# A change to a kernel

A Trainium2 kernel in raw Bass. Each change is traced through the code before it is run; then its result is given, and at the end why.

## The inputs

From the reference program:

~~~python
D_MODEL = 1024
BATCH = 1
SEQ = 1024
DEPTH = 1
DEC_BATCH = 1
DEC_SEQ = 32
PAST_LEN = 256
CHUNK = 64
Q_BLOCK = 128
EPS = 1e-6
DA_HEADS = 4
DA_DK = 64
DA_DV = 2 * DA_DK
DA_QK = DA_HEADS * 2 * DA_DK
DA_WIDTH = DA_HEADS * DA_DV
GLA_HEADS = 4
GLA_DK = 64
GLA_DV = 128
GLA_KW = GLA_HEADS * GLA_DK
GLA_VW = GLA_HEADS * GLA_DV
GLA_GATE_RANK = 16
GLA_TAU = 16.0
IN_SIZES = (DA_QK, DA_QK, DA_WIDTH, DA_WIDTH, GLA_KW, GLA_KW, GLA_VW, GLA_VW, GLA_GATE_RANK, 2 * D_MODEL)
D_IN = sum(IN_SIZES)
kernel_name = "hybrid_diffattn_gla_streaming_step"
_drawn_inputs = setup_inputs
def setup_inputs(seed: int = 0) -> dict:
    key = jax.random.key(seed)
    ks = jax.random.split(key, 20)
    f32 = jnp.float32
    nrm = lambda k, shape, s: (jax.random.normal(k, shape, f32) * s)
    return {
        "x_prompt": nrm(ks[0], (BATCH, SEQ, D_MODEL), 1.0),
        "x_sample": nrm(ks[1], (DEC_BATCH, DEC_SEQ, D_MODEL), 1.0),
        "cache_k": nrm(ks[2], (DEPTH, DEC_BATCH, PAST_LEN, DA_HEADS, 2, DA_DK), 1.0),
        "cache_v": nrm(ks[3], (DEPTH, DEC_BATCH, PAST_LEN, DA_HEADS, DA_DV), 1.0),
        "state_gla": nrm(ks[4], (DEPTH, DEC_BATCH, GLA_HEADS, GLA_DK, GLA_DV), 1.0),
        "norm_in_g": 1.0 + nrm(ks[5], (DEPTH, D_MODEL), 0.02),
        "w_in": nrm(ks[6], (DEPTH, D_MODEL, D_IN), D_MODEL ** -0.5),
        "w_alpha_up": nrm(ks[7], (DEPTH, GLA_GATE_RANK, GLA_KW), GLA_GATE_RANK ** -0.5),
        "b_alpha": nrm(ks[8], (DEPTH, GLA_KW), 0.1),
        "lambda_q1": nrm(ks[9], (DEPTH, DA_DK), 0.1),
        "lambda_k1": nrm(ks[10], (DEPTH, DA_DK), 0.1),
        "lambda_q2": nrm(ks[11], (DEPTH, DA_DK), 0.1),
        "lambda_k2": nrm(ks[12], (DEPTH, DA_DK), 0.1),
        "da_norm_g": 1.0 + nrm(ks[13], (DEPTH, DA_DV), 0.02),
        "gla_norm_g": 1.0 + nrm(ks[14], (DEPTH, GLA_DV), 0.02),
        "w_branch_a": nrm(ks[15], (DEPTH, DA_WIDTH, D_MODEL), DA_WIDTH ** -0.5),
        "w_branch_b": nrm(ks[16], (DEPTH, GLA_VW, D_MODEL), GLA_VW ** -0.5),
        "w_out": nrm(ks[17], (DEPTH, D_MODEL, D_MODEL), D_MODEL ** -0.5),
        "norm_final_g": 1.0 + nrm(ks[18], (D_MODEL,), 0.02),
    }
def setup_inputs(seed=0):
    import zlib
    import numpy as np
    out = dict(_drawn_inputs(seed))
    spreads = {}
    factors = {'lambda_q1': 31.112,
     'lambda_k1': 45.773,
     'lambda_k2': 31.752,
     'da_norm_g': 37.558,
     'gla_norm_g': 30.898,
     'norm_final_g': 8.416,
     'lambda_q2': 8.0}
    for name, (base, spread) in spreads.items():
        noise = np.random.default_rng([zlib.crc32(name.encode()), seed]).standard_normal(out[name].shape)
        drawn = base * np.exp(spread * noise) if base else spread * noise
        out[name] = __import__('jax').numpy.asarray(drawn.astype(out[name].dtype))
    for name, factor in factors.items():
        out[name] = (out[name] * factor).astype(out[name].dtype)
    return out
~~~

## The kernel

This version passes the check below. Parts that the changes do not touch are left out, as marked.

~~~python
from contextlib import ExitStack
import numpy as np
import concourse.bass as bass
from concourse import mybir
D = 1024
SEQ, DEC, PAST = 1024, 32, 256
T = SEQ + DEC
P = 128
KD_ = D // P
TT = SEQ // P
NTT = TT + 1
TH = T // 3
H = 4
DK, DV = 64, 128
GDK, GDV = 64, 128
RANK = 16
EPS = 1e-6
SCALE = DK ** -0.5
LAM_INIT = 0.8 - 0.6
NLEV = 7
NCO = 3
NFI = NLEV - NCO
MIDL = 4
KC = T + PAST
O_DQ, O_DK, O_DV, O_DG = 0, 512, 1024, 1536
O_GQ, O_GK, O_GV, O_GG = 2048, 2304, 2560, 3072
O_GA, O_MG = 3584, 3600
BIG = -1e30
DRAIN = (2, 3, 3, 2)
A_SPLITS = {0: 0, 1: 1, 3: 2, 6: 3, 8: 4, 10: 5, 11: 6, 13: 7, 15: 8, 17: 9, 19: 10}
LATE = [("b", 0), ("b", 1), ("b", 2), ("b", 3), ("a", 0), ("a", 1), ("o", 0), ("o", 1), ("a", 2), ("o", 2), ("o", 3), ("o", 4),
        ("a", 3), ("o", 5), ("o", 6), ("o", 7)]
STEPS = H * NTT
COLS = {"ga": O_GA, "gk": O_GK, "gq": O_GQ, "gv": O_GV, "gg": O_GG, "mg": O_MG,
        "dq": O_DQ, "dk": O_DK, "dv": O_DV, "dg": O_DG}
X_ORDER = """sq0 ms0 xn0 sq1 ms1 sq2 ms2 xn1 xn2 gain hi0 hi1 lo0 xt0,0 xt0,1 xt0,2 xt0,3 lo1 sq3 ms3 unit0,0,0
# ... lines 37 to 39 left out
XG = [range(3 * g, 3 * g + 3) for g in range(3)]
G_KEPT = 2 * 2 * 8 * P + NTT * 2 * GDV + 2 * T + 2 * P + 2 * NLEV * 64 + 3 * 2 * P + 2 * T + NTT * 2 * P + 2 * P + (NLEV + 2) * P + NLEV * 64 + 4 * GDV
REST = G_KEPT - (3 * T + KC + (NTT + 2) * DV + 3 * SEQ + 2 * TT * P + 3 * DV)
OSC = 2.0 ** -40
OCLAMP = 2.0 ** 60
LAM_BOUND = 2.0 ** 110
OINF = 2.0 ** 48
def ntok(i):
    return P if i < TT else DEC
def levels(n):
    return [l for l in range(NLEV) if (64 >> l) < n]
def groups(nt):
    return [range(b, min(b + 4, nt)) for b in range(0, nt, 4)]
def key_tiles(i):
    if i < TT:
        return [(P * k, P, k) for k in range(i + 1)]
    return [(0, DEC, TT), (DEC, P, TT + 1), (DEC + P, P, TT + 2)]
def cols_of(i):
    return (0, P * (i + 1)) if i < TT else (SEQ, DEC + PAST)
def phases():
    def heads(h):
        return [("dv", h), ("dq", h), ("dk", h), ("dg", h)]
    def mg(a, b):
        return [("mg", n) for n in range(a, b)]
# ... lines 64 to 71 left out
def projection_tiles():
    return [(k, i, COLS[k] + P * i) for part in phases().values() for k, i in part]
def unit_no(t, th):
    return 2 * th + t if t < 2 else 3 * t + th
def units_done(t):
    return unit_no(t, 2) + 1
# ... lines 78 to 81 left out
    def whole(kind, i):
        for th in range(3):
            unit(kind, i, th)
    def flush():
        while later:
            stages.append(later.pop(0))
# ... lines 88 to 121 left out
    def shares(units, weights):
        out, done = [], 0
        for n in range(len(weights)):
            upto = round(len(units) * sum(weights[:n + 1]) / sum(weights))
            out.append(units[done:upto])
            done = upto
        return out
# ... lines 129 to 175 left out
        def at_step(n):
            return divmod(n, NTT) if 0 <= n < STEPS else None
# ... lines 178 to 205 left out
    def load(s):
        return sum(w * len(key_tiles((s - n) % NTT)) for n, w in ((0, 2), (1, 1), (2, 2)))
# ... lines 208 to 239 left out
def branch_pieces():
    return [(h, 0, T, NTT) for h in range(H - 1)] + [(H - 1, TH * th, TH * (th + 1), -(-TH * (th + 1) // P)) for th in range(3)]
def hybrid_kernel(nc, a, o):
    F = mybir.dt.float32
    R = mybir.dt.float32r
    ALU = mybir.AluOpType
    ACT = mybir.ActivationFunctionType
    AX = mybir.AxisListType
    tiles = projection_tiles()
    stages = stage_list(tiles)
    NP_ = len(tiles)
    ft_tiles = [t for t, (k, _, _) in enumerate(tiles) if k not in ("ga", "gk", "gq", "dq", "dk")]
    ft_no = {t: n for n, t in enumerate(ft_tiles)}
    silu_no = {t: n for n, t in enumerate([t for t in ft_tiles if tiles[t][0] in ("gg", "dg")])}
    NFT = 2
# ... lines 255 to 277 left out
    def x_rows(i):
        return xp[0, P * i:P * (i + 1), :] if i < TT else xs[0, :, :]
    y_p, y_s, nk_p, nv_p, ng_p, nk_s, nv_s, ng_s = o
    tanh_dram = nc.dram_tensor("merge_tanh_scratch", (16, P, T), F, kind="Internal").ap()
    ob_dram = nc.dram_tensor("gla_branch_scratch", (P, H * T), F, kind="Internal").ap()
    ctx = ExitStack()
    with ctx:
        def sem(name):
            return ctx.enter_context(nc.semaphore(name))
        def keep(name, shape, dt=F):
            return ctx.enter_context(nc.sbuf_tensor(name, shape, dt))
# ... lines 289 to 298 left out
        FT = [keep(f"feature_stage{s}", [P, T]) for s in range(NFT)]
        inner = ExitStack()
        OAB = inner.enter_context(nc.sbuf_tensor("branch_out", [P, H, T], F))
        inner.close()
        BLA = keep("da_branch_lo", [P, H, T], R)
        stat = keep("stats", [P, 64])
        sm = keep("softmax_stats", [P, 4, 8])
        def region(build):
            inner = ExitStack()
            got = build(lambda name, shape, dt=F: inner.enter_context(nc.sbuf_tensor(name, shape, dt)))
            inner.close()
            return got
        def region_a(kind):
            inner = ExitStack()
            def al(name, shape, dt=R):
                return inner.enter_context(nc.sbuf_tensor(name, shape, dt))
            if kind == "x":
                got = (al("x_hi", [P, KD_, T]), al("x_lo", [P, KD_, T]))
            elif kind == "gla_branch":
                got = (al("mix_b", [P, KD_, T], F), al("gla_branch_hi", [P, H, T]), al("gla_branch_lo", [P, H, T]))
            else:
                got = (al("mixed_hi", [P, KD_, T]), al("w_out_hi1", [P, KD_, 512]), al("w_out_lo1", [P, KD_, 512]))
            return inner, got
# ... lines 322 to 329 left out
        g = region(lambda al: dict(
            E=[al(f"decays{s}", [P, 8, P]) for s in range(2)], QE=[al(f"q_decayed{s}", [P, 8, P]) for s in range(2)],
            GV=al("gla_v", [P, NTT, 2 * GDV]), GG=al("gla_gate", [P, 2, T]),
            KDT=[al(f"k_to_end{s}", [P, P]) for s in range(2)], ML=al("level_scores", [P, 2, NFI, 64]), KD=al("k_decayed_to_end", [P, P]), REST0=al("recurrent_pad0", [P, 2 * NCO * 64 - P]),
            KSQ=al("square_junk", [P, 2, GDV]), AT=al("gla_scores", [P, 2, P]), ON=al("gla_out", [P, 2, GDV]),
            GK=al("gla_k", [P, T]), GQ=al("gla_q", [P, T]), LA=al("log_alpha", [P, NTT, 2 * P]),
            LAH=al("log_alpha_hi", [P, P], R), LAL=al("log_alpha_lo", [P, P], R),
            GM=al("running_sums", [P, P], R), MK=al("level_masks", [P, NFI, 64]), CM=al("coarse_mask", [P, P]),
            BC=al("log_decay", [P, P]), REST=al("recurrent_pad", [P, NCO * 64 + (NLEV - 1) * P]),
            S=al("state", [P, 2, GDV]), SS=al("state_sample", [P, 2, GDV]),
            GAF=al("gate_rank", [2 * RANK, T]), GA=al("gate_rank_stacked", [6 * RANK, T], R),
            WUF=al("w_alpha", [6 * RANK, 2 * P]), WU=al("w_alpha_stacked", [6 * RANK, 2 * P], R),
            LW=al("log_alpha_work", [P, NTT * 2 * P])))
        def attention(al):
            low = dict(
                GATE=[al(f"da_gate{s}", [P, T]) for s in range(2)], Q1=al("da_q1", [P, T]), K1=al("da_k1", [P, KC]),
                V1=al("da_v1", [P, NTT + 2, DV]),
                P0=[al(f"probs0_{s}", [P, SEQ]) for s in range(2)], P1=al("probs1", [P, SEQ]),
                AT=[al(f"probsT{s}", [P, TT, P]) for s in range(2)],
                OS=al("da_out", [P, DV]), OC=al("da_out_scaled", [P, DV]), ONA=al("da_out_normed", [P, DV]))
            al("recurrent_rest", [P, REST - H * T])
            low["OBS"] = al("gla_branch_stage", [P, H, T])
            high = dict(
                Q0=al("da_q0", [P, T]), K0=al("da_k0", [P, KC]), V0=al("da_v0", [P, NTT + 2, DV]),
                CK=al("cache_k_stage", [P, 2, P]), MR=al("chunk_mask", [P, P + 64]), TM=al("tokens_stage", [P, NTT, P]))
            both = {**low, **high}
            return {**both, **{x: [both[x + "0"], both[x + "1"]] for x in "QKV"}}
        t_ = region(attention)
        GMF = g["LW"][:, 0:P]
        LW9 = g["LW"][:, :].rearrange("p (i f) -> p i f", i=NTT)
        def final_products(al):
            got = al("mixed_lo", [P, KD_, T], R), al("w_out_hi0", [P, KD_, 512], R)
            al("mix_pad", [P, TH])
            al("da_branch_pad", [P, G_KEPT - H * T - KD_ * T - KD_ * 512 - TH])
            got += (al("da_branch_hi", [P, H, T], R), al("w_out_lo0", [P, KD_, 512], R))
            al("gate_place", [P, 2 * P + P + 64 + NTT * P + T + KC + (NTT + 2) * DV - KD_ * 512])
            return got
        MXL, WOH0, BHA, WOL0 = region(final_products)
        WOH, WOL = (WOH0, WOH1), (WOL0, WOL1)
        MXS = BHA[:, :, :].rearrange("p h t -> p (h t)")[:, 0:KD_ * 2 * DEC].rearrange("p (k b t) -> p k b t", k=KD_, b=2)
        PJ = [ctx.enter_context(nc.psum_tensor(f"proj_bank{s}", [P, 512], F)) for s in range(2)]
        SC = ctx.enter_context(nc.psum_tensor("score_banks", [P, 4, 512], F))
        TB = [ctx.enter_context(nc.psum_tensor(f"turn_bank{b}", [P, 512], F)) for b in range(2)]
        s_gin = sem("norm_in_loaded")
        s_gaint = sem("norm_in_transposed")
        s_gain = sem("norm_in_gain_set")
        s_ident = sem("identity_loaded")
        s_const = sem("consts_loaded")
        s_half = sem("minus_half_set")
        s_dwork = sem("dve_chain")
        s_xload = [sem(f"x_rows_loaded{s}") for s in range(NTT)]
        s_xss = sem("x_sumsq")
        s_xms = sem("x_meansq")
        s_xrs = sem("x_rstd")
# ... lines 384 to 437 left out
        s_lam = sem("lambda_done")
        s_lame = sem("lambda_exp")
        s_obld = sem("gla_branch_loaded")
        s_bh = sem("gla_branch_hi")
        s_xldone = sem("x_lo_thirds_used")
        s_bl = sem("gla_branch_lo")
        s_ah = sem("da_branch_hi")
        s_al = sem("da_branch_lo")
        s_bunit = sem("gla_branch_product_done")
        s_bout = sem("gla_branch_product_out")
        s_tld = [sem(f"merge_tanh_loaded{s}") for s in range(3)]
        s_aunit = sem("da_branch_product_done")
        s_mixa = sem("mix_a")
        s_mix = sem("mix_done")
        s_mxh = sem("mixed_hi_written")
        s_mxl = sem("mixed_lo_written")
        s_mxs = sem("sample_stationary_set")
        s_gconst = sem("gla_consts_loaded")
        s_mrld = sem("chunk_mask_loaded")
        s_gfin = sem("final_gain_loaded")
        s_xres = [sem(f"residual_loaded{s}") for s in range(3)]
        s_y = sem("out_product_done")
        s_y2 = sem("residual_added")
        s_yss = sem("y_sumsq")
        s_yms = sem("y_meansq")
        s_yrs = sem("y_rstd")
        s_yo = sem("y_written")
        s_yst = [sem(f"y_stored{s}") for s in range(3)]
        block = ctx.enter_context(nc.Block())
        LATE_POOL = NP_ + 5
        NM = NP_ + KD_
        NW = NM + KD_
        pieces = branch_pieces()
        def filled(eng, st):
            eng.wait_ge(s_full[bank_of[st]], nth[st])
        def freed(eng, st):
            eng.wait_ge(s_free[bank_of[st]], nth[st])
        def psum3(bank, n, c):
            return bank[:, 0:n * c].rearrange("p (a b) -> p a b", a=n)
# ... lines 477 to 479 left out
        def store_y(sp, i):
            sp.wait_ge(s_yo, i + 1)
            dst = y_p[0, P * i:P * (i + 1), :] if i < TT else y_s[0, :, :]
            if i < TT:
                sp.dma_start(dst, OAB_rows[i % 3][0:ntok(i), :]).then_inc(s_yst[i % 3], 16)
                return
            for e in range(2):
                sp.wait_ge(s_yo, i + 1 + e)
                c = slice(512 * e, 512 * (e + 1))
                sp.dma_start(dst[:, c], OAB_rows[i % 3][0:ntok(i), c]).then_inc(s_yst[i % 3], 16)
        def raw_ready(eng, w):
            eng.wait_ge(s_raw[w % 2], sum(32 if NP_ <= v and LATE[v - NP_][0] != "o" else 16 for v in range(w % 2, w + 1, 2)))
        GAW = w_hi[0][:, :, :].rearrange("p k n -> p (k n)")[:, 0:KD_ * 4 * RANK].rearrange("p (k b n) -> p k b n", k=KD_, b=4)
        def halves(w):
            if w == 0:
                return GAW[:, :, 0, :], GAW[:, :, 1, :]
            kind, i = LATE[w - NP_] if w >= NP_ else ("in", w)
            if kind == "o":
                c = slice(P * (i % 4), P * (i % 4 + 1))
                return WOH[i // 4][:, :, c], WOL[i // 4][:, :, c]
            slot = i % 2 if kind == "in" else (NP_ + i) % 2
            return w_hi[slot][:, :, :], w_lo[slot][:, :, :]
# ... lines 502 to 518 left out
        def split_lo(w):
            dve_.wait_ge(s_whi, w + 1)
            nc.vector.tensor_tensor(halves(w)[1], raw[w % 2][:, :, 0:P if w else RANK], halves(w)[0].bitcast(F),
                                    ALU.subtract).then_inc(s_wlo, 1)
        def split_lo_late(w):
            pool_.wait_ge(s_whi, w + 1)
            if w == LATE_POOL:
                pool_.wait_ge(s_wlo, w)
            nc.gpsimd.tensor_tensor(halves(w)[1], raw[w % 2][:, :, :], halves(w)[0].bitcast(F),
                                    ALU.subtract).then_inc(s_wlo, 1)
        def tok(i):
            return slice(P * i, P * i + ntok(i))
        def second(ap, l, n):
            half = 64 >> l
            return ap.rearrange("p (b two w) -> p b two w", two=2, w=half)[:, 0:n // (2 * half), 1, :]
        act_, dve_, pool_ = nc.scalar, nc.vector, nc.gpsimd
        mg_slots = [ft_no[ft_at["mg", i]] % NFT for i in (14, 15)]
        gates = [t_["TM"][:, :, :].rearrange("p i f -> p (i f)")[:, 0:T], FT[mg_slots[0]][:, :], FT[mg_slots[1]][:, :]]
        def evac_parts(i, gr):
            if i < TT:
                return [(P, gr[0], gr[-1] + 1)]
            return [(DEC, 0, 1), (P, 1, 3)]
        @block.sync
        def _(sp):
# ... lines 543 to 559 left out
            def load_cache_v(h):
                sp.dma_start(t_["V"][h % 2][:, NTT:NTT + 2, :], a["cache_v"][0, 0, :, h, :]
                             .rearrange("(i p) d -> p i d", p=P)).then_inc(s_cvld, 16)
            def load_x(i):
                sp.dma_start(rows[i][0:ntok(i), :], x_rows(i)).then_inc(s_xload[i], 16)
            for i in range(3):
                load_x(i)
            sp.dma_start(ident[:, :], a["c_ident"]).then_inc(s_ident, 16)
            sp.dma_start(gin[0:KD_, 0:P], a["norm_in_g"].rearrange("l (k p) -> (l k) p", p=P)).then_inc(s_gin, 16)
            load_w(0)
# ... lines 570 to 576 left out
            sp.dma_start(norm_g[:, 1:2], a["gla_norm_g"].rearrange("l p -> p l")).then_inc(s_const, 16)
            sp.dma_start(GMF, a["c_running_sums"]).then_inc(s_gconst, 16)
            sp.dma_start(g["MK"][:, :, :], a["c_level_masks"]).then_inc(s_gconst, 16)
            sp.dma_start(g["CM"][:, :], a["c_coarse_mask"]).then_inc(s_gconst, 16)
            sp.wait_ge(s_gateset, 1)
            for r in (0, RANK, 2 * RANK, 4 * RANK):
# ... lines 583 to 585 left out
            for st in stages:
# ... lines 587 to 614 left out
                elif kind == "tokens" and st[2] == 2 and tiles[st[1]][0] != "gv":
# ... lines 616 to 621 left out
                    else:
                        dp_, ds_ = dp[0, 0, :, h, :].rearrange("(i p) d -> p i d", p=P), ds[0, 0, :, h, :]
                    rows_ = t_["TM"] if tk == "dk" else t_["V"][h % 2]
                    sp.dma_start(dp_, rows_[:, 0:TT, :]).then_inc(s_tmst, 16)
                    sp.dma_start(ds_, rows_[0:DEC, TT, :]).then_inc(s_tmst, 16)
                elif kind == "obload":
                    sp.wait_ge(s_obst, 16)
                    sp.dma_start(t_["OBS"][:, :, :].rearrange("p h t -> p (h t)"), ob_dram).then_inc(s_obld, 16)
                elif kind == "gate":
                    n = st[1]
                    if n == 0:
                        sp.wait_ge(s_tmst, 32 * 2 * H)
                        for s in range(NFT):
                            sp.wait_ge(s_mgst[s], 16 * (seen[s] - (s == mg_slots[1])))
                    elif n < 3:
                        sp.wait_ge(s_mgst[mg_slots[n - 1]], 16 * seen[mg_slots[n - 1]])
                    elif n <= KD_ + 2:
                        sp.wait_ge(s_bout, 3 * (n - 2))
                    else:
                        sp.wait_ge(s_mixa, 3 * (n - KD_ - 2))
                    sp.dma_start(gates[n % 3], tanh_dram[KD_ * (1 - n // KD_) + n % KD_, :, :]).then_inc(s_tld[n % 3], 16)
                elif kind == "cload":
                    h = st[1]
                    if h == 0:
                        sp.wait_ge(s_laset, 1)
                        sp.dma_start(t_["MR"][:, :], a["c_chunk_mask"]).then_inc(s_mrld, 16)
                    else:
                        filled(sp, ("cache", h - 1))
                    sp.dma_start(t_["CK"][:, :, :], a["cache_k"][0, 0, :, h, :, :]
                                 .rearrange("(i p) m d -> p i (m d)", p=P)).then_inc(s_ckld, 16)
                    if h == 0:
                        load_cache_v(0)
                elif kind == "vload":
                    h = st[1]
                    if h >= 2:
                        filled(sp, ("aV", h - 2, NTT - 1))
                    load_cache_v(h)
            sp.wait_ge(s_aunit, 3 * KD_)
            for i in range(2):
                sp.dma_start(OAB_rows[i][0:ntok(i), :], x_rows(i)).then_inc(s_xres[i], 16)
            sp.dma_start(G_bc, a["norm_final_g"].rearrange("(a n) -> a n", a=1)
                         .partition_broadcast(P)[:, 0, :]).then_inc(s_gfin, 16)
            for i in range(2, NTT):
                if i >= 3:
# ... lines 666 to 675 left out
        def _(act):
            def square_x(i):
                act.wait_ge(s_xload[i], 16)
                n = ntok(i)
                if i:
                    act.wait_ge(s_xss, i)
                nc.scalar.activation(FT[0][0:n, 0:D], rows[i][0:n, :], ACT.Square,
                                     accum_out=stat[0:n, i:i + 1]).then_inc(s_xss, 1)
            for st in stages:
# ... lines 685 to 689 left out
                elif kind == "xt":
                    q, k = st[1], st[2]
                    b = KD_ * q + k
                    cols = slice(P * XG[q][0], min(P * (XG[q][-1] + 1), T))
                    act.wait_ge(s_xt, b + 1)
                    if b == 0:
                        act.wait_ge(s_gain, 1)
                    nc.scalar.activation(XH[:, k, cols], SC[:, b % 4, 0:cols.stop - cols.start], ACT.Copy,
                                         scale=gain[:, k:k + 1]).then_inc(s_xh, 1)
                elif kind == "lam":
# ... lines 700 to 703 left out
                elif kind == "unit" and st[3] == 1:
                    t, th = st[1], st[2]
                    tk, i, _ = tiles[t]
                    u = unit_no(t, th)
                    cols = slice(TH * th, TH * (th + 1))
                    bank = PJ[u % 2][:, 0:TH]
                    if th == 0 and t in ft_no and ft_no[t] >= NFT:
# ... lines 711 to 745 left out
                elif kind == "gr":
                    th = st[1]
                    cols = slice(TH * th, TH * (th + 1))
                    if th == 0:
                        act.wait_ge(s_gateset, 1)
# ... lines 751 to 755 left out
                elif kind == "la":
                    LW = LW9
# ... lines 758 to 760 left out
                    act.wait_ge(s_gm, 1)
                    z8 = SC[:, :, :].rearrange("p b (i f) -> p (b i) f", f=2 * P)
                    nc.scalar.activation(LW[:, 0:TT, :], z8, ACT.Abs).then_inc(s_ab, 1)
                    nc.scalar.activation(LW[0:DEC, TT, :], turn[0:DEC, 0:2 * P], ACT.Abs).then_inc(s_ab, 1)
                elif kind == "la2":
                    LW = LW9
# ... lines 767 to 769 left out
                elif kind == "la3":
                    LW = LW9
# ... lines 772 to 793 left out
                elif kind == "gE":
# ... lines 795 to 797 left out
                    E = g["E"][k % 2]
# ... lines 799 to 840 left out
                elif kind == "aunit":
                    f, th = st[1], st[2]
                    v = 3 * f + th
                    act.wait_ge(s_mix, v + 1)
                    nc.scalar.activation(MXH[:, f, TH * th:TH * (th + 1)], SC[:, v % 4, 0:TH], ACT.Copy).then_inc(s_mxh, 1)
                elif kind == "cache":
                    h = st[1]
                    filled(act, st)
                    nc.scalar.activation(t_["K"][h % 2][:, T:KC], turn[:, 0:PAST], ACT.Copy).then_inc(free, 1)
                elif kind == "aS":
                    h, i = st[1], st[2]
# ... lines 852 to 938 left out
        def _(dve):
            chain = [0]
            def link(ins):
                chain[0] += 1
                ins.then_inc(s_dwork, 1)
                dve.wait_ge(s_dwork, chain[0])
# ... lines 945 to 951 left out
            def mean_square(i):
                n = ntok(i)
                dve.wait_ge(s_xss, i + 1)
                if i >= 2:
                    dve.wait_ge(s_xrs, i - 1)
                nc.vector.tensor_scalar(stat[0:n, 16 + i % 2:17 + i % 2], stat[0:n, i:i + 1], 1.0 / D, EPS,
                                        ALU.mult, ALU.add).then_inc(s_xms, 1)
            u_last = 3 * KD_
            def mixed_lo(v):
                f, th = divmod(v, 3)
                cols = slice(TH * th, TH * (th + 1))
                dve.wait_ge(s_mxh, v + 1)
                nc.vector.tensor_tensor(MXL[:, f, cols], SC[:, v % 4, 0:TH], MXH[:, f, cols].bitcast(F),
                                        ALU.subtract).then_inc(s_mxl, 1)
            for st in stages:
# ... lines 967 to 1009 left out
                elif kind == "la":
                    LA, LW = g["LA"], LW9
# ... lines 1012 to 1016 left out
                elif kind == "la3":
                    LA, LW = g["LA"], LW9
# ... lines 1019 to 1048 left out
                elif kind == "gE":
                    j, c = st[1], st[2]
                    k, n = NTT * j + c, ntok(c)
                    E = g["E"][k % 2]
# ... lines 1053 to 1061 left out
                    for p, (l0, l1) in enumerate(((levels(n)[0], MIDL), (MIDL, NLEV))):
# ... lines 1063 to 1065 left out
                        if p == 0:
                            nc.vector.tensor_copy(stat[:, 40 + k % 2:41 + k % 2], E[:, NLEV, n - 1:n])
                        link(nc.vector.tensor_tensor(g["QE"][k % 2][:, l0:lq, 0:n], E[:, l0:lq, 0:n],
                                                     q_now.broadcast_to([P, lq - l0, n]), ALU.mult))
                        nc.vector.tensor_tensor(E[:, l0:l1, 0:n], E[:, l0:l1, 0:n],
                                                k_now.broadcast_to([P, l1 - l0, n]), ALU.mult).then_inc(s_qk, 1)
                elif kind == "gL":
# ... lines 1073 to 1075 left out
                    L = slice(ls[0], NFI)
                    ML, AT = g["ML"], g["AT"]
                    dve.wait_ge(s_gdg, k + 1)
                    if k:
                        dve.wait_ge(s_gatt, k)
                    nc.vector.tensor_tensor(AT[0:n, :, 0:n], SC[0:n, 0:2, 0:n],
                                            g["CM"][0:n, 0:n].unsqueeze(1).broadcast_to([n, 2, n]),
                                            ALU.mult).then_inc(s_gdiag, 1)
                    dve.wait_ge(s_gl, k + 1)
                    for e in range(2 if n < P else 1):
                        if n < P:
                            link(nc.vector.tensor_tensor(
                                ML[0:n, e, L, 0:n // 2],
                                SC[0:n, 2 + e, 0:NFI * 64].rearrange("p (l t) -> p l t", l=NFI)[:, L, 0:n // 2],
                                g["MK"][0:n, L, 0:n // 2], ALU.mult))
                        else:
                            link(nc.vector.tensor_tensor(
                                ML[:, :, :, :].rearrange("p e l t -> p e (l t)"), SC[:, 2:4, 0:NFI * 64],
                                g["MK"][:, :, :].rearrange("p l t -> p (l t)").unsqueeze(1)
                                .broadcast_to([P, 2, NFI * 64]), ALU.mult))
                elif kind == "gA":
# ... lines 1097 to 1099 left out
                    ML, AT = g["ML"], g["AT"]
                    for l in ls:
# ... lines 1102 to 1105 left out
                        if l != ls[-1]:
                            link(last)
                    last.then_inc(s_gatt, 1)
                elif kind == "gO":
# ... lines 1110 to 1115 left out
                    S = g["S"] if c < TT else g["SS"]
                    bs = bank_of["gS", j, c]
                    for e in range(2):
                        r = slice(64 * e, 64 * e + 64)
                        up = TB[bs][r, GDV * e:GDV * (e + 1)]
                        if c == 0:
# ... lines 1122 to 1136 left out
                elif kind == "bsplit":
                    cols = slice(TH * st[1], TH * (st[1] + 1))
                    dve.wait_ge(s_bh, st[1] + 1)
                    nc.vector.tensor_tensor(BLB[:, :, cols], t_["OBS"][:, :, cols], BHB[:, :, cols].bitcast(F),
# ... lines 1141 to 1146 left out
                elif kind == "bunit":
                    f, th = st[1], st[2]
                    u = 3 * f + th
                    cols = slice(TH * th, TH * (th + 1))
                    dve.wait_ge(s_bunit, u + 1)
                    dve.wait_ge(s_tld[f % 3], 16 * (f // 3 + 1))
                    nc.vector.scalar_tensor_tensor(out=MB[:, f, cols], in0=gates[f % 3][:, cols], scalar=1.0, in1=PJ[u % 2][:, 0:TH],
                                                   op0=ALU.add, op1=ALU.mult).then_inc(s_bout, 1)
                elif kind == "aunit":
                    f, th = st[1], st[2]
                    v = 3 * f + th
                    cols = slice(TH * th, TH * (th + 1))
                    dve.wait_ge(s_aunit, v + 1)
                    if v == 0:
                        dve.wait_ge(s_tmst, 32 * 2 * H)
                    dve.wait_ge(s_tld[(KD_ + f) % 3], 16 * ((KD_ + f) // 3 + 1))
                    nc.vector.scalar_tensor_tensor(out=SC[:, v % 4, 0:TH], in0=gates[(KD_ + f) % 3][:, cols], scalar=1.0,
                                                   in1=SC[:, v % 4, 0:TH], op0=ALU.add, op1=ALU.mult).then_inc(s_mixa, 1)
                    dve.wait_ge(s_mixa, v + 1)
                    dve.wait_ge(s_bout, u_last)
                    nc.vector.tensor_tensor(SC[:, v % 4, 0:TH], SC[:, v % 4, 0:TH], MB[:, f, cols], ALU.add).then_inc(s_mix, 1)
                    if v:
                        mixed_lo(v - 1)
                elif kind == "aN":
                    h, i = st[1], st[2]
                    s, n = NTT * h + i, ntok(i)
                    dve.wait_ge(s_ors, s + 1)
                    if s:
                        h1, i1 = divmod(s - 1, NTT)
                        filled(dve, ("aO", h1, i1))
                    nc.vector.tensor_scalar(t_["ONA"][0:n, :], t_["OS"][0:n, :], stat[0:n, 61:62],
                                            stat[0:n, 60:61], ALU.mult, ALU.mult).then_inc(s_ona, 1)
                elif kind == "aS":
                    h, i = st[1], st[2]
                    s, n, nk = NTT * h + i, ntok(i), cols_of(i)[1]
                    mm = sm[0:n, s % 4, :]
                    for m in range(2):
                        dve.wait_ge(s_sc, 2 * s + m + 1)
                        link(nc.vector.reduce_max(mm[:, m:m + 1],
                                                  SC[0:n, 2 * m:2 * m + 2, :].rearrange("p b c -> p (b c)")[:, 0:nk],
                                                  axis=AX.X))
                        nc.vector.tensor_scalar(mm[:, 2 + m:3 + m], mm[:, m:m + 1], -SCALE, None,
                                                ALU.mult).then_inc(s_nb, 1)
                elif kind == "aC":
                    h, i = st[1], st[2]
                    s, n, nk = NTT * h + i, ntok(i), cols_of(i)[1]
                    mm = sm[0:n, s % 4, :]
                    dve.wait_ge(s_ex, 2 * (s + 1))
                    link(nc.vector.reciprocal(mm[:, 6:8], mm[:, 4:6]))
                    link(nc.vector.tensor_scalar(mm[:, 7:8], mm[:, 7:8], mm[:, 4:5], lam[0:n, 5:6],
                                                 ALU.mult, ALU.mult))
                    a0 = t_["P0"][s % 2][0:n, 0:nk]
                    nc.vector.scalar_tensor_tensor(out=a0, in0=t_["P1"][0:n, 0:nk], scalar=mm[:, 7:8],
                                                   in1=a0, op0=ALU.mult, op1=ALU.add).then_inc(s_a, 1)
                elif kind == "aV":
                    h, i = st[1], st[2]
                    s, n = NTT * h + i, ntok(i)
                    filled(dve, st)
                    if s:
                        dve.wait_ge(s_ona, s)
                        dve.wait_ge(s_oss, s)
                    nc.vector.tensor_scalar(t_["OS"][0:n, :], turn[0:n, 0:DV], sm[0:n, s % 4, 6:7], None,
                                            ALU.mult).then_inc(free, 1)
                    freed(dve, st)
                    link(nc.vector.tensor_scalar(t_["OC"][0:n, :], t_["OS"][0:n, :], OSC, OCLAMP, ALU.mult, ALU.min))
                    nc.vector.tensor_scalar(t_["OC"][0:n, :], t_["OC"][0:n, :], -OCLAMP, None,
                                            ALU.max).then_inc(s_oc, 1)
                elif kind == "aQ":
                    h, i = st[1], st[2]
                    s, n = NTT * h + i, ntok(i)
                    dve.wait_ge(s_oss, s + 1)
                    link(nc.vector.tensor_scalar(stat[0:n, 60:61], stat[0:n, 58:59], OINF, OSC, ALU.is_lt, ALU.mult))
                    nc.vector.tensor_scalar(stat[0:n, 59:60], stat[0:n, 58:59], 1.0 / DV, EPS * OSC * OSC,
                                            ALU.mult, ALU.add).then_inc(s_oms, 1)
                elif kind == "aO":
# ... lines 1222 to 1229 left out
            def final(i):
                n = ntok(i)
                dve.wait_ge(s_yrs, i + 1)
                width = D if i < TT else 512
                for c0 in range(0, D, width):
                    r = OAB_rows[i % 3][0:n, c0:c0 + width]
                    nc.vector.scalar_tensor_tensor(out=r, in0=r, scalar=stat[0:n, 34:35], in1=G_bc[0:n, c0:c0 + width],
                                                   op0=ALU.mult, op1=ALU.mult).then_inc(s_yo, 1)
# ... lines 1238 to 1241 left out
            for i in range(NTT):
                n = ntok(i)
                dve.wait_ge(s_xres[i % 3], 16 * (i // 3 + 1))
                for e in range(2):
# ... lines 1246 to 1248 left out
                    if i == TT:
                        link(nc.vector.scalar_tensor_tensor(out=r, in0=SC[n:2 * n, y % 4, :], scalar=0.5, in1=r,
                                                            op0=ALU.mult, op1=ALU.add))
                    nc.vector.scalar_tensor_tensor(out=r, in0=SC[0:n, y % 4, :], scalar=0.5, in1=r,
                                                   op0=ALU.mult, op1=ALU.add).then_inc(s_y2, 1)
                if i:
# ... lines 1255 to 1260 left out
        def _(pe):
            def three(out, wh, wl, xh, xl, first, last):
                nc.tensor.matmul(out, wh, xh, start=first, stop=False)
                nc.tensor.matmul(out, wh, xl, start=False, stop=False)
                return nc.tensor.matmul(out, wl, xh, start=False, stop=last)
            for st in stages:
                kind = st[0]
                b = bank_of.get(st, 0)
                turn, full, free = TB[b], s_full[b], s_free[b]
                def take():
                    if nth[st] > 1:
                        pe.wait_ge(free, nth[st] - 1)
# ... lines 1273 to 1276 left out
                elif kind == "xt":
# ... lines 1278 to 1282 left out
                    for e, i in enumerate(XG[q]):
                        n = ntok(i)
                        last = nc.tensor.transpose(SC[:, b % 4, P * e:P * e + n], rows[i][0:n, P * k:P * (k + 1)],
                                                   ident[0:n, 0:n])
                    last.then_inc(s_xt, 1)
                elif kind == "ulo":
# ... lines 1289 to 1293 left out
                    for k in range(KD_):
                        last = nc.tensor.matmul(PJ[u % 2][:, 0:TH], w_hi[t % 2][:, k, :], XL[:, k, TH * th:TH * (th + 1)],
                                                start=k == 0, stop=False)
                    last.then_inc(s_xldone, 1)
                elif kind == "unit":
                    t, th = st[1], st[2]
                    u = unit_no(t, th)
                    cols = slice(TH * th, TH * (th + 1))
                    bank = PJ[u % 2][:, 0:TH]
                    if st[3] == 0:
# ... lines 1304 to 1354 left out
                elif kind in ("rank", "la"):
# ... lines 1356 to 1362 left out
                    for i in XG[st[1] if kind == "rank" else 2]:
                        out = SC[:, i // 2, 2 * P * (i % 2):2 * P * (i % 2 + 1)] if i < TT else turn[0:DEC, 0:2 * P]
                        last = nc.tensor.matmul(out, g["GA"][:, tok(i)], g["WU"][:, :], start=True, stop=True)
                    if kind == "la":
                        last.then_inc(full, 1)
# ... lines 1368 to 1370 left out
                    x = t_["K"][tiles[t][1] % 2] if tiles[t][0] == "dk" else FT[ft_no[t] % NFT]
# ... lines 1372 to 1375 left out
                elif kind == "gE":
# ... lines 1377 to 1381 left out
                    take()
                    nc.tensor.matmul(turn[:, 0:n], g["LAH"][0:n, :], g["GM"][0:n, 0:n], start=True, stop=False)
                    nc.tensor.matmul(turn[:, 0:n], g["LAL"][0:n, :], g["GM"][0:n, 0:n], start=False, stop=True).then_inc(full, 1)
                elif kind == "gK":
                    k, n = NTT * st[1] + st[2], ntok(st[2])
# ... lines 1387 to 1389 left out
                elif kind == "gL":
# ... lines 1391 to 1398 left out
                    for k0, k1 in keys:
                        for e in range(2):
                            r = slice(64 * e, 64 * e + 64)
                            last = nc.tensor.matmul(SC[k0:k1, e, 0:n], g["GK"][r, P * c + k0:P * c + k1], g["GQ"][r, tok(c)],
                                                    start=True, stop=True)
                    for l in levels(n):
                        w = 64 >> l
                        for k0 in range(0, n if l < NCO else 0, 2 * w):
                            for e in range(2):
                                r = slice(64 * e, 64 * e + 64)
                                last = nc.tensor.matmul(SC[k0:k0 + w, e, k0 + w:k0 + 2 * w], g["E"][k % 2][r, l, k0:k0 + w],
                                                        g["QE"][k % 2][r, l, k0 + w:k0 + 2 * w], start=True, stop=True)
                    last.then_inc(s_gdg, 1)
                    if k:
                        pe.wait_ge(s_gatt, k)
                    for l in levels(n):
                        for k0, k1 in keys if l >= NCO else ():
                            for e in range(2):
                                r = slice(64 * e, 64 * e + 64)
                                last = nc.tensor.matmul(SC[k0:k1, 2 + e, 64 * (l - NCO):64 * (l - NCO) + n // 2],
                                                        g["E"][k % 2][r, l, k0:k1],
                                                        second(g["QE"][k % 2][r, l, :], l, n), start=True, stop=True)
                    last.then_inc(s_gl, 1)
                elif kind == "gO":
# ... lines 1423 to 1426 left out
                    S = g["S"] if c < TT else g["SS"]
# ... lines 1428 to 1431 left out
                    if c:
                        nc.tensor.matmul(turn[0:n, 0:2 * GDV], g["QE"][k % 2][:, 7, 0:n],
                                         S[:, :, :].rearrange("p e v -> p (e v)"), start=True, stop=False)
                    for e in range(2):
                        last = nc.tensor.matmul(turn[0:n, GDV * e:GDV * (e + 1)], g["AT"][0:n, e, 0:n],
# ... lines 1437 to 1439 left out
                elif kind == "gS":
# ... lines 1441 to 1444 left out
                    for e in range(2):
                        last = nc.tensor.matmul(turn[64 * e:64 * e + 64, GDV * e:GDV * (e + 1)],
                                                g["KDT"][k % 2][0:n, 64 * e:64 * e + 64],
                                                g["GV"][0:n, c, GDV * e:GDV * (e + 1)], start=True, stop=True)
                    last.then_inc(full, 1)
                elif kind == "gT":
# ... lines 1451 to 1454 left out
                    for e in range(2):
                        last = nc.tensor.transpose(turn[:, n * e:n * (e + 1)], g["ON"][0:n, e, :], ident[0:n, 0:n])
                    last.then_inc(full, 1)
                elif kind == "cache":
                    h = st[1]
                    pe.wait_ge(s_ckld, 16 * (h + 1))
                    take()
                    for e in range(2):
                        last = nc.tensor.transpose(turn[:, P * e:P * (e + 1)], t_["CK"][:, e, :], ident[:, :])
                    last.then_inc(full, 1)
                elif kind == "aS":
                    h, i = st[1], st[2]
                    s, n = NTT * h + i, ntok(i)
                    c0, nk = cols_of(i)
                    if i == 0:
                        pe.wait_ge(s_uout, units_done(ft_at["dk", h]))
                    if i == TT:
                        freed(pe, ("cache", h))
                    if not s:
                        pe.wait_ge(s_mrld, 16)
                    nb = -(-nk // 512)
                    for b in range(nb):
                        w = min(512, nk - 512 * b)
                        cc = slice(c0 + 512 * b, c0 + 512 * b + w)
                        masked = i < TT and b == nb - 1
                        done = [None, None]
                        for m in range(2):
                            r = slice(64 * m, 64 * m + 64)
                            if s and b == 0:
                                pe.wait_ge(s_ex, 2 * s - 1 + m)
                            done[m] = nc.tensor.matmul(SC[0:n, 2 * m + b, 0:w], t_["Q"][h % 2][r, tok(i)],
                                                       t_["K"][h % 2][r, cc], start=True, stop=not masked)
                        for m in range(2) if masked else ():
                            r = slice(64 * m, 64 * m + 64)
                            done[m] = nc.tensor.matmul(SC[0:n, 2 * m + b, w - 64:w], t_["MR"][r, 0:P],
                                                       t_["MR"][r, P:P + 64], start=False, stop=True)
                    for m in range(2):
                        done[m].then_inc(s_sc, 1)
                elif kind == "aX":
                    h, i, q = st[1], st[2], st[3]
                    s, n = NTT * h + i, ntok(i)
                    kt = key_tiles(i)
                    gr = groups(len(kt))[q]
                    pe.wait_ge(s_a, s + 1)
                    take()
                    for e in gr:
                        c0, w, _ = kt[e]
                        last = nc.tensor.transpose(psum3(turn, 4, P)[0:w, e - gr[0], 0:n],
                                                   t_["P0"][s % 2][0:n, c0:c0 + w], ident[0:n, 0:n])
                    last.then_inc(full, 1)
                elif kind == "aV":
                    h, i = st[1], st[2]
                    s, n = NTT * h + i, ntok(i)
                    kt = key_tiles(i)
# ... lines 1509 to 1515 left out
                    for e, (_, w, vt) in enumerate(kt):
                        last = nc.tensor.matmul(turn[0:n, 0:DV], t_["AT"][s % 2][0:w, e, 0:n], t_["V"][h % 2][0:w, vt, :],
                                                start=e == 0, stop=e == len(kt) - 1)
                    last.then_inc(full, 1)
# ... lines 1520 to 1525 left out
            for i in range(NTT):
                n = ntok(i)
                for e in range(2):
# ... lines 1529 to 1537 left out
                    for k in range(KD_):
                        pe.wait_ge(s_mxl, 3 * k + 1 + min((P * i + n - 1) // TH, 2))
                        if i == TT:
                            both = MXS[:, k, :, :].rearrange("p b t -> p (b t)")
                            out = SC[0:2 * n, y % 4, :]
                            nc.tensor.matmul(out, both, WOH[e][:, k, :], start=k == 0, stop=False)
                            last = nc.tensor.matmul(out, both, WOL[e][:, k, :], start=False, stop=k == KD_ - 1)
                            continue
                        last = three(SC[0:n, y % 4, :], MXH[:, k, tok(i)], MXL[:, k, tok(i)],
                                     WOH[e][:, k, :], WOL[e][:, k, :], k == 0, k == KD_ - 1)
                    last.then_inc(s_y, 1)
_INS = ["x_prompt", "x_sample", "cache_k", "cache_v", "state_gla", "norm_in_g", "w_in", "w_alpha_up", "b_alpha",
        "lambda_q1", "lambda_k1", "lambda_q2", "lambda_k2", "da_norm_g", "gla_norm_g",
        "w_branch_a", "w_branch_b", "w_out", "norm_final_g"]
_OUTS = [(1, SEQ, D), (1, DEC, D), (1, 1, SEQ, H, 2, DK), (1, 1, SEQ, H, DV), (1, 1, H, GDK, GDV),
         (1, 1, DEC, H, 2, DK), (1, 1, DEC, H, DV), (1, 1, H, GDK, GDV)]
def constants():
    s, t = np.arange(P)[:, None], np.arange(P)[None, :]
    sums = (s <= t).astype(np.float32)
    masks = np.zeros((P, NFI, 64), np.float32)
    coarse = np.eye(P, dtype=np.float32)
    for l in range(NLEV):
        half = 64 >> l
        if l < NCO:
            coarse[(s // (2 * half) == t // (2 * half)) & (s % (2 * half) < half) & (t % (2 * half) >= half)] = 1.0
        else:
            c = np.arange(64)[None, :]
            masks[:, l - NCO, :] = (s // (2 * half) == c // half) & (s % (2 * half) < half)
    chunk = np.zeros((P, P + 64), np.float32)
    for r in (0, 64):
        chunk[r, 0:64] = 1.0
        chunk[r, P:] = BIG
    return {"c_ident": np.eye(P, dtype=np.float32), "c_running_sums": sums, "c_level_masks": masks, "c_coarse_mask": coarse, "c_chunk_mask": chunk}
def kernel(**inputs):
    import concourse.bacc as _bacc
    from concourse.bass_utils import run_bass_kernel_spmd as _run
    nc = _bacc.Bacc("TRN2", target_bir_lowering=False, num_devices=1)
    arrays, aps = {}, {}
    for name, arr in [(n, np.ascontiguousarray(inputs[n])) for n in _INS] + list(constants().items()):
        arrays[f"in_{name}"] = arr
        aps[name] = nc.dram_tensor(f"in_{name}", arr.shape, mybir.dt.from_np(arr.dtype), kind="ExternalInput").ap()
    outs = [nc.dram_tensor(f"out_{i}", s, mybir.dt.float32, kind="ExternalOutput").ap() for i, s in enumerate(_OUTS)]
    hybrid_kernel(nc, aps, outs)
    r = _run(nc, [arrays], core_ids=[0])
    return tuple(r.results[0][f"out_{i}"] for i in range(len(_OUTS)))
~~~

## The check

Each version is built for the chip and then run in the instruction-level simulator with its race detector on. The run must end, and the outputs must be finite and agree with the reference within bounds. A version can fail by a data race, a semaphore race, a deadlock, NaN or inf, wrong values, a read of memory that it has not written, or a refusal by the build. The simulator fills memory that was never written with NaN and refuses most reads of bytes that still belong to an earlier tile.

## Change 1, to the kernel above

~~~diff
--- before.py
+++ after.py
@@ -351,7 +351,7 @@
             low["OBS"] = al("gla_branch_stage", [P, H, T])
             high = dict(
                 Q0=al("da_q0", [P, T]), K0=al("da_k0", [P, KC]), V0=al("da_v0", [P, NTT + 2, DV]),
-                CK=al("cache_k_stage", [P, 2, P]), MR=al("chunk_mask", [P, P + 64]), TM=al("tokens_stage", [P, NTT, P]))
+                CK=al("cache_k_stage", [P, 2, P]), TM=al("tokens_stage", [P, NTT, P]))
             both = {**low, **high}
             return {**both, **{x: [both[x + "0"], both[x + "1"]] for x in "QKV"}}
         t_ = region(attention)
@@ -362,7 +362,7 @@
             al("mix_pad", [P, TH])
             al("da_branch_pad", [P, G_KEPT - H * T - KD_ * T - KD_ * 512 - TH])
             got += (al("da_branch_hi", [P, H, T], R), al("w_out_lo0", [P, KD_, 512], R))
-            al("gate_place", [P, 2 * P + P + 64 + NTT * P + T + KC + (NTT + 2) * DV - KD_ * 512])
+            al("gate_place", [P, 2 * P + NTT * P + T + KC + (NTT + 2) * DV - KD_ * 512])
             return got
         MXL, WOH0, BHA, WOL0 = region(final_products)
         WOH, WOL = (WOH0, WOH1), (WOL0, WOL1)
@@ -453,7 +453,6 @@
         s_mxl = sem("mixed_lo_written")
         s_mxs = sem("sample_stationary_set")
         s_gconst = sem("gla_consts_loaded")
-        s_mrld = sem("chunk_mask_loaded")
         s_gfin = sem("final_gain_loaded")
         s_xres = [sem(f"residual_loaded{s}") for s in range(3)]
         s_y = sem("out_product_done")
@@ -644,7 +643,6 @@
                     h = st[1]
                     if h == 0:
                         sp.wait_ge(s_laset, 1)
-                        sp.dma_start(t_["MR"][:, :], a["c_chunk_mask"]).then_inc(s_mrld, 16)
                     else:
                         filled(sp, ("cache", h - 1))
                     sp.dma_start(t_["CK"][:, :, :], a["cache_k"][0, 0, :, h, :, :]
@@ -1182,6 +1180,9 @@
                     mm = sm[0:n, s % 4, :]
                     for m in range(2):
                         dve.wait_ge(s_sc, 2 * s + m + 1)
+                        if i < TT:
+                            w = nk - 64
+                            link(nc.vector.memset(SC[0:64, 2 * m + w // 512, w % 512:w % 512 + 64], BIG))
                         link(nc.vector.reduce_max(mm[:, m:m + 1],
                                                   SC[0:n, 2 * m:2 * m + 2, :].rearrange("p b c -> p (b c)")[:, 0:nk],
                                                   axis=AX.X))
@@ -1470,24 +1471,17 @@
                         pe.wait_ge(s_uout, units_done(ft_at["dk", h]))
                     if i == TT:
                         freed(pe, ("cache", h))
-                    if not s:
-                        pe.wait_ge(s_mrld, 16)
                     nb = -(-nk // 512)
                     for b in range(nb):
                         w = min(512, nk - 512 * b)
                         cc = slice(c0 + 512 * b, c0 + 512 * b + w)
-                        masked = i < TT and b == nb - 1
                         done = [None, None]
                         for m in range(2):
                             r = slice(64 * m, 64 * m + 64)
                             if s and b == 0:
                                 pe.wait_ge(s_ex, 2 * s - 1 + m)
                             done[m] = nc.tensor.matmul(SC[0:n, 2 * m + b, 0:w], t_["Q"][h % 2][r, tok(i)],
-                                                       t_["K"][h % 2][r, cc], start=True, stop=not masked)
-                        for m in range(2) if masked else ():
-                            r = slice(64 * m, 64 * m + 64)
-                            done[m] = nc.tensor.matmul(SC[0:n, 2 * m + b, w - 64:w], t_["MR"][r, 0:P],
-                                                       t_["MR"][r, P:P + 64], start=False, stop=True)
+                                                       t_["K"][h % 2][r, cc], start=True, stop=True)
                     for m in range(2):
                         done[m].then_inc(s_sc, 1)
                 elif kind == "aX":
@@ -1563,11 +1557,7 @@
         else:
             c = np.arange(64)[None, :]
             masks[:, l - NCO, :] = (s // (2 * half) == c // half) & (s % (2 * half) < half)
-    chunk = np.zeros((P, P + 64), np.float32)
-    for r in (0, 64):
-        chunk[r, 0:64] = 1.0
-        chunk[r, P:] = BIG
-    return {"c_ident": np.eye(P, dtype=np.float32), "c_running_sums": sums, "c_level_masks": masks, "c_coarse_mask": coarse, "c_chunk_mask": chunk}
+    return {"c_ident": np.eye(P, dtype=np.float32), "c_running_sums": sums, "c_level_masks": masks, "c_coarse_mask": coarse}
 def kernel(**inputs):
     import concourse.bacc as _bacc
     from concourse.bass_utils import run_bass_kernel_spmd as _run
~~~

### Trace

1. The diff, hunk by hunk.
 - `attention`: buffer `MR` (P + 64 = 192 words per partition) leaves the list between `CK` and `TM`.
 - `final_products`: `gate_place` shrinks by 192 words.
 - Semaphore `s_mrld` is removed.
 - SP `cload`: the DMA into `MR` is removed.
 - DVE `aS`: a memset of `SC[0:64, 2 * m + w // 512, ...]` to `BIG` is added, linked, for i < TT.
 - PE `aS`: the wait on `s_mrld` and the masking matmuls are removed; `stop=True` everywhere.
 - `constants`: `c_chunk_mask` is removed.

2. Mask geometry. The old matmul put ones on query rows 0:64 and `BIG` on the last 64 columns. The new code has `w = nk - 64`.
 - i=0: nk=128, w=64, bank 2m, columns 64:128.
 - i=3: nk=512, w=448, bank 2m, columns 448:512.
 - i=4: nk=640, w=576, bank 2m+1, columns 64:128.
 - i=7: nk=1024, w=960, bank 2m+1, columns 448:512.

 These are exactly the old columns, and none crosses a bank. A score added to -1e30 rounds to about -1e30 anyway, so the values agree.

3. Legality of the memset. It is a VectorE write to PSUM of 4-byte elements on partitions 0:64, which the Trainium skill allows in its PSUM rules. `SC` is F.

4. Does the memset meet PE in a bank? DVE waits `s_sc >= 2*s + m + 1`. With nb=2, PE issues banks 0, 2, 1, 3, and `done[0]` is the matmul into bank 1. Matmuls complete in program order, so at 2s+1 banks 0 and 1 are finished and PE can be only in bank 3. For m=1, banks 2 and 3 are finished. PE's next step waits `s_ex >= 2*s - 1 + m`, and the exp behind that count uses the bias that `s_nb` announces. No conflict here.

5. Neighbours on DVE. `link` waits for the memset before `reduce_max`, and `reduce_max` is linked before the `s_nb` increment. ACT's exp lines are left out, but they need the bias counted by `s_nb`, which follows the memset.

6. PE flags. Every remaining matmul has `start=True`, with one matmul per bank per step, so nothing depends on old accumulation bits. The removed wait guarded only `MR`. `chunk` and `s_mrld` have no other printed user.

7. Layout: does anything rely on where `TM` sits? `low` plus its pads sums to G_KEPT, because `REST` is G_KEPT less the other low buffers and `OBS` fills the H*T taken off. `high` therefore starts at G_KEPT: Q0 1056, K0 1312, V0 11*128=1408, total 3776; CK 256 brings it to 4032. Before, MR reached 4224 and `TM` was [4224, 5376). Now `TM` is [4032, 5184). All sizes are multiples of 32 words, so no alignment gap is apparent.

8. `final_products`: 8448 + 4096 + 352 + (G_KEPT - 4224 - 8448 - 4096 - 352) = G_KEPT - 4224, then `BHA` of 4224 ends at G_KEPT. `WOL0` is 8*512 = 4096 words, at offsets [0, 4096) from G_KEPT. `gate_place` is now 256 + 1152 + 3776 - 4096 = 1088, so the region still ends where `high` ends. The end is consistent, but the interior is not: `WOL0` [0, 4096) and `TM` [4032, 5184) share 64 words on every partition. Previously 128 words lay between them.

9. Which contents share those words? In `WOL0`, offset 4032 is k=7, columns 448:512. `halves` sends ("o", 3) to columns 384:512 of `WOL[0]`, so the low split of o3 writes them. On the other side `gates[0]` is `TM` flattened to 0:T, so its columns 0:64 are those words. Tanh tiles n = 0, 3, ..., 15 are loaded there.

10. Are the two lifetimes apart? aunit f reads `gates[(KD_ + f) % 3]`: f=1 (n=9), f=4 (n=12), f=7 (n=15) use `gates[0]`, at th=0 for columns 0:64. In LATE, o3 is index 10 and a3 is index 12. Four a-pieces serve eight f, so a3 serves f=6 and 7. From index 5 on, low splits go to GpSimd through `split_lo_late`, in LATE order on one counter `s_wlo`, so o3's low half is written before a3's, hence before f=7 can run. The lifetimes overlap.

11. What orders the o3 write against the gate traffic? The printed waits of `split_lo_late` are only `s_whi` and, at LATE_POOL, `s_wlo`; none concerns `s_tld` or `s_mixa`. SP loads n=12 after `s_mixa >= 6` and n=15 after `s_mixa >= 15`, with no wait on `s_wlo` in that branch. `split_hi` and the placement of the splits are left out, so an indirect order through ACT is possible.

12. Testing that indirect order. `A_SPLITS` has 11 entries and LATE has 11 pieces from index 5, which suggests (the using line is not printed) that o3, entry 5, falls near a-unit 10. ACT there has passed `s_mix` of about 10, which covers the f=1 reads. The n=12 load may start once 6 is reached, and its completion is first observed by DVE at v=12. GpSimd's write of o3 would then be unordered with the f=4 read of v=12.

13. If every such pair were ordered after all, the contents still conflict. The n=15 tile would land after o3's low half and leave tanh values in k=7, columns 448:512, which the out product reads as `WOL[0]`. Values up to 1 in place of rounding remainders would be grossly wrong. If instead o3 is written last, a gate tile is spoilt for tokens 0:64.

14. Weighing. The masking by memset holds in columns, order and legality. The failure is the shift of `TM` onto the tail of `WOL0`: 64 words with writers on GpSimd and an SP DMA queue, and a reader on DVE, with no printed wait joining GpSimd's write to the other two. The race detector should meet the unordered pair before the outputs are compared; wrong values are the second possibility should unseen waits order every pair.

Verdict before the run: it fails with a data race (chance of passing: 4 in 100).

### Result

The version read memory that it had not written, or went out of bounds.

~~~text
RuntimeError: Attempt to read data for sbuf tensor tokens_stage (id: 93) accessed memory that's potentially conflicting with
  - w_out_lo0 (line 308, 
~~~

## Trying a fix

Steps 8 and 9 found this fault: `w_out_lo0` fills words [0, 4096) past G_KEPT and `tokens_stage` now starts at 4032, so 64 words are shared. The message names both tensors and is cut after line 308. Restoring the 192 words as padding is enough.

~~~diff
--- before.py
+++ after.py
@@ -352,5 +352,7 @@
             high = dict(
                 Q0=al("da_q0", [P, T]), K0=al("da_k0", [P, KC]), V0=al("da_v0", [P, NTT + 2, DV]),
-                CK=al("cache_k_stage", [P, 2, P]), TM=al("tokens_stage", [P, NTT, P]))
+                CK=al("cache_k_stage", [P, 2, P]))
+            al("tokens_gap", [P, P + 64])
+            high["TM"] = al("tokens_stage", [P, NTT, P])
             both = {**low, **high}
             return {**both, **{x: [both[x + "0"], both[x + "1"]] for x in "QKV"}}
@@ -363,5 +365,5 @@
             al("da_branch_pad", [P, G_KEPT - H * T - KD_ * T - KD_ * 512 - TH])
             got += (al("da_branch_hi", [P, H, T], R), al("w_out_lo0", [P, KD_, 512], R))
-            al("gate_place", [P, 2 * P + NTT * P + T + KC + (NTT + 2) * DV - KD_ * 512])
+            al("gate_place", [P, 2 * P + P + 64 + NTT * P + T + KC + (NTT + 2) * DV - KD_ * 512])
             return got
         MXL, WOH0, BHA, WOL0 = region(final_products)
~~~

`TM` returns to [4224, 5376) past G_KEPT, 128 words beyond the end of `WOL0`, and `gate_place` again ends with it. Every placement and the space total equal those of the version that passed. The memset mask stays. What remains is a fault the first one hid: the removed `s_mrld` wait may have ordered something else, or the memset may race. Steps 4 to 6 speak against both, so passing is likely. Chance of passing: 92 in 100.

The patched version passed the check.

The run confirms that giving `TM` its old offset ends the refusal, and that the memset mask passes; the patched version was not run on a chip. The patch cures the fault and adds no order. It gives up the 192 words that removing `MR` freed, where 64 would part `TM` from `WOL0`. The `gate_place` hunk was not tested alone, so its need is unproven.

## Why change 1 failed

The deciding rule comes from the check's description: most reads of bytes that still belong to an earlier tile are refused. The message names the two tensors but, as printed, not the instruction that read. Before the change, `MR`'s 192 words put `TM` 128 words past `WOL0`, and that distance alone protected the gate tiles; no printed wait did.

A chip would very likely be harmed too (not run; the lines that place the splits and the waits for their results are left out). By step 10, o3's low half is written before gate tile n = 15 is last used. Gate tile n = 15 also uses the shared words, and the output product needs `WOL[0]` afterwards, so either a gate tile or the weights' low half is spoilt.

The trace in hindsight. Steps 8 to 10 found the real overlap, and their numbers hold on recount. Step 14 went wrong: "The race detector should meet the unordered pair before the outputs are compared". It weighed only a race and wrong values.

It did not consider the rule, stated with the check, that the simulator refuses most reads of bytes that still belong to an earlier tile. A DVE gate read that follows the o3 write, with no gate load into those words in between, is refused at the read itself, whether or not semaphores order the two. Step 13 described just that order ("If instead o3 is written last, a gate tile is spoilt") but treated it as a matter of values only.

Step 12 argued the race from an inferred place for the split. It remains unproved, as the message reports no race. The memset masking, examined in steps 2 to 6, is kept by the patched version.

To carry over. When a buffer is removed from one of several overlaid SBUF layouts, recompute the offset of every later buffer against the other layouts whose lifetimes overlap it, not only the end of the region. If two live names share bytes, weigh the simulator's ownership refusal beside the race detector.
